# A change to a kernel

A Trainium2 kernel in Tile for eight cores. Each change is traced through the code before it is run; then its result is given, and at the end why.

## The inputs

From the reference program:

~~~python
D_MODEL = 1024
BATCH = 1
SEQ = 256
DEPTH = 2
MIX_A = 512
SGU_GROUPS = 4
SGU_DG = MIX_A // SGU_GROUPS
CHUNK = 128
N_Q_HEADS = 8
N_KV_HEADS = 2
HEAD_DIM = 64
GQ = N_Q_HEADS // N_KV_HEADS
MIX_B = N_Q_HEADS * HEAD_DIM
MIX_WIDTH = MIX_A + MIX_B
WINDOW = 128
BLOCK = 128
N_BUCKETS = 32
MAX_DISTANCE = 128
D_FF = 2816
IN_COLS = 2 * MIX_A + MIX_B + 2 * N_KV_HEADS * HEAD_DIM
EPS = 1e-6
NEG_INF = -1e30
kernel_name = "hybrid_sgu_swa_macaron_encoder"
_drawn_inputs = setup_float32
def setup_float32(seed: int = 0) -> dict:
    key = jax.random.key(0)
    ks = jax.random.split(key, 20)
    f = jnp.float32
    nrm = lambda k, shape, scale: jax.random.normal(k, shape, f) * scale
    gain = lambda k, shape: 1.0 + 0.05 * jax.random.normal(k, shape, f)
    return {
        "x": jax.random.normal(ks[0], (BATCH, SEQ, D_MODEL), f),
        "ffn1_norm": gain(ks[1], (DEPTH, D_MODEL)),
        "ffn1_w_in": nrm(ks[2], (DEPTH, D_MODEL, 2 * D_FF), D_MODEL ** -0.5),
        "ffn1_w_out": nrm(ks[3], (DEPTH, D_FF, D_MODEL), D_FF ** -0.5),
        "mix_norm": gain(ks[4], (DEPTH, D_MODEL)),
        "w_mix_in": nrm(ks[5], (DEPTH, D_MODEL, IN_COLS), D_MODEL ** -0.5),
        "sgu_norm": gain(ks[6], (DEPTH, MIX_A)),
        "sgu_w": nrm(ks[7], (DEPTH, SGU_GROUPS, CHUNK, CHUNK), 0.5 * CHUNK ** -0.5),
        "sgu_b": gain(ks[8], (DEPTH, SGU_GROUPS, CHUNK)),
        "q_norm": gain(ks[9], (DEPTH, HEAD_DIM)),
        "k_norm": gain(ks[10], (DEPTH, HEAD_DIM)),
        "sink": nrm(ks[11], (DEPTH, N_Q_HEADS), 0.5),
        "rel_bias": nrm(ks[12], (N_BUCKETS, N_Q_HEADS), 0.5),
        "w_mix_out": nrm(ks[13], (DEPTH, MIX_WIDTH, D_MODEL), MIX_WIDTH ** -0.5),
        "ffn2_norm": gain(ks[14], (DEPTH, D_MODEL)),
        "ffn2_w_in": nrm(ks[15], (DEPTH, D_MODEL, 2 * D_FF), D_MODEL ** -0.5),
        "ffn2_w_out": nrm(ks[16], (DEPTH, D_FF, D_MODEL), D_FF ** -0.5),
    }
def setup_float32(seed=0):
    import zlib
    import numpy as np
    out = dict(_drawn_inputs(seed))
    spreads = {}
    factors = {'sgu_norm': 3.929, 'q_norm': 8.0, 'k_norm': 8.0, 'sink': 8.0}
    for name, (base, spread) in spreads.items():
        noise = np.random.default_rng([zlib.crc32(name.encode()), seed]).standard_normal(out[name].shape)
        drawn = base * np.exp(spread * noise) if base else spread * noise
        out[name] = __import__('jax').numpy.asarray(drawn.astype(out[name].dtype))
    for name, factor in factors.items():
        out[name] = (out[name] * factor).astype(out[name].dtype)
    return out
def setup_inputs():
    return {k: jnp.asarray(v).astype(jnp.bfloat16) for k, v in setup_float32(0).items()}
~~~

## The kernel

This version passes the check below.

~~~python
import math
import ml_dtypes
import numpy as np
from concourse import mybir
import concourse.bass as bass
BF = mybir.dt.bfloat16
HF = mybir.dt.float16
F32 = mybir.dt.float32
A = mybir.AluOpType
AF = mybir.ActivationFunctionType
AX = mybir.AxisListType
ET = mybir.EngineType
G8 = [list(range(8))]
ALL = ("core_a", "core_b", "hbm")
D = 1024
EPS = 1e-6
GC = math.sqrt(2.0 / math.pi)
EHI = float(ml_dtypes.bfloat16(EPS / D))
ELO = float(ml_dtypes.bfloat16(EPS / D - EHI))
FF = ((1, 0), (2, 0), (1, 1), (2, 1))
def input_shard_spec():
    return {
        "ffn1_w_out": (None, ALL, None),
        "w_mix_out": (None, None, ALL),
        "mix_norm": (None, ALL),
        "ffn2_norm": (None, ALL),
        "sgu_norm": (None, ALL),
        "sgu_w": (None, ("core_a", "core_b"), None, None),
        "sgu_b": (None, ("core_a", "core_b"), None),
        "sink": (None, ALL),
        "rel_bias": (None, ALL),
    }
def _bucket(rel):
    nb, max_dist = 16, 128
    ret = (rel > 0).astype(np.int32) * nb
    n = np.abs(rel)
    me = nb // 2
    large = me + (np.log(np.maximum(n, 1).astype(np.float32) / me) / math.log(max_dist / me) * (nb - me)).astype(np.int32)
    large = np.minimum(large, nb - 1)
    return ret + np.where(n < me, n, large).astype(np.int32)
def _consts():
    c = np.zeros((33, 512), np.float32)
    t = np.arange(512) - 255
    b = _bucket(t)
    ok = np.abs(t) <= 128
    for i in range(512):
        c[b[i] if ok[i] else 32, i] = 1.0
    return c.astype(ml_dtypes.bfloat16)
def kernel(tc, ins, outs):
    nc = tc.nc
    PE, V, S, P = nc.tensor, nc.vector, nc.scalar, nc.gpsimd
    x, out = ins["x"], outs[0]
    const_d = nc.inline_tensor(_consts(), name="k_consts")
    vskew = nc.dram_tensor("vskew", [128, 512], BF, kind="Internal")
    with (
        tc.sbuf_pool(name="wp", bufs=1) as wp,
        tc.sbuf_pool(name="rp", bufs=1) as rp,
        tc.sbuf_pool(name="sb", bufs=1) as sb,
        tc.sbuf_pool(name="sb2", bufs=2) as sb2,
        tc.psum_pool(name="ps", bufs=1) as ps,
    ):
        pid = nc.sync.partition_id()
        S.preload_act_table_set("natural_log_exp_and_others")
        ra = {s: [rp.tile([128, 8, 128], HF, name=f"ra{s}{h}") for h in range(2)] for s in (0, 2, 3)}
        rcs = {s: [rp.tile([64, 8, 128], HF, name=f"rcs{s}{h}") for h in range(2)] for s in (1, 4)}
        rca = {s: [rp.tile([64, 8, 128], HF, name=f"rca{s}{h}") for h in range(2)] for s in (1, 4)}
        rh01 = [rp.tile([128, 8, 2, 128], HF, name=f"rh01{h}") for h in range(2)]
        rh2 = [rp.tile([96, 8, 128], HF, name=f"rh2{h}") for h in range(2)]
        rg = [[rp.tile([128, 8, 128], HF if s < 5 else BF, name=f"rg{s}{h}") for h in range(2)] for s in range(6)]
        rs = [[rp.tile([8, 128], BF, name=f"rs{s}{h}") for h in range(2)] for s in range(5)]
        shared = [t[:] for grp in (*ra.values(), *rcs.values(), *rca.values(), rh01, rh2, *rg, *rs) for t in grp]
        cst = wp.tile([33, 512], BF, name="cst")
        ident = wp.tile([128, 128], BF, name="ident")
        identh = wp.tile([128, 128], HF, name="identh")
        idhalf = wp.tile([128, 128], HF, name="idhalf")
        identf = wp.tile([128, 128], F32, name="identf")
        ones = wp.tile([128, 128], BF, name="ones")
        blk = wp.tile([128, 128], BF, name="blk")
        ehi = wp.tile([8, 128], BF, name="ehi")
        elo = wp.tile([8, 128], BF, name="elo")
        eps1 = wp.tile([128, 1], F32, name="eps1")
        eps2 = wp.tile([128, 1], F32, name="eps2")
        xa = [wp.tile([128, 1024], BF, name=f"xa{h}") for h in range(2)]
        xo = [wp.tile([128, 128], BF, name=f"xo{h}") for h in range(2)]
        grow = wp.tile([13, 128], BF, name="grow")
        gcol = wp.tile([128, 13], F32, name="gcol")
        wg, wu, wo = {}, {}, {}
        for f, l in FF:
            wg[f, l] = wp.tile([128, 8, 352], BF, name=f"wg{f}{l}")
            wu[f, l] = wp.tile([128, 8, 352], BF, name=f"wu{f}{l}")
            wo[f, l] = wp.tile([128, 3, 1024] if (f, l) != (2, 1) else [128, 3, 8, 128], BF, name=f"wo{f}{l}")
        wm = [wp.tile([128, 8, 384], BF, name=f"wm{l}") for l in range(2)]
        wmo = [wp.tile([64, 2, 8, 128], BF, name=f"wmo{l}") for l in range(2)]
        wsn = wp.tile([128, 2, 128], BF, name="wsn")
        wsT = [wp.tile([128, 128], BF, name=f"wsT{l}") for l in range(2)]
        brow = wp.tile([1, 2, 128], BF, name="brow")
        gqr = wp.tile([2, 64], BF, name="gqr")
        gkr = wp.tile([2, 64], BF, name="gkr")
        gqk2 = wp.tile([2, 2, 64], F32, name="gqk2")
        gqkc = wp.tile([128, 2], F32, name="gqkc")
        gs = wp.tile([128, 2, 64], BF, name="gs")
        snk = wp.tile([128, 2], BF, name="snk")
        relc = wp.tile([33, 1], BF, name="relc")
        bias = [[wp.tile([128, 258], BF, name=f"bias{l}{h}") for h in range(2)] for l in range(2)]
        vb16 = wp.tile([128, 512], BF, name="vb16")
        wz = vb16
        zz = [wp.tile([128, 256], HF, name=f"zz{h}") for h in range(2)]
        wq = []
        def pbank(shape, dt, name, tag):
            n = 2048 // (4 if dt == F32 else 2)
            t = ps.tile([128, n], dt, name=name, tag=tag)
            v = t[0 : shape[0], 0 : math.prod(shape[1:])]
            return v if len(shape) == 2 else v.rearrange("p (a b) -> p a b", b=shape[2])
        def dep(a, b):
            tc.add_manual_dep(a.ins, b.ins.name, mybir.DependencyInfo(mybir.DependencyClass.Sync, mybir.DependencyReason.DATA), reason="pace")
        debt = [0.0]
        def release(us, inst=None):
            debt[0] += us
            while wq and debt[0] > 0:
                c, fn = wq.pop(0)
                debt[0] -= c
                i = fn()
                if inst is not None:
                    dep(i, inst)
        def ld_in(f, l):
            w = ins[f"ffn{f}_w_in"][l, :, :]
            def one(t, o, c):
                return 1.08, lambda: nc.sync.dma_start(out=t[f, l][:, 4 * c : 4 * c + 4, :], in_=w[512 * c : 512 * c + 512, bass.ds(pid * 352 + o, 352)].rearrange("(r p) c -> p r c", p=128))
            wq.extend([one(wg, 0, 0), one(wg, 0, 1), one(wu, 2816, 0), one(wu, 2816, 1)])
        def ld_out(f, l):
            w = ins[f"ffn{f}_w_out"][l, :, :]
            t = wo[f, l]
            for k in range(3):
                n = (128, 128, 96)[k]
                if (f, l) == (2, 1):
                    s = w[:, bass.ds(pid * 128, 128)].rearrange("(r q) d -> r q d", q=352)[:, 128 * k : 128 * k + n, :].rearrange("r p d -> p r d")
                    wq.append((1.4, lambda s=s, n=n, k=k: nc.sync.dma_start(out=t[0:n, k, :, :], in_=s)))
                else:
                    s = w[128 * k : 128 * k + n, :] if f == 1 else w[bass.ds(pid * 352 + 128 * k, n), :]
                    wq.append((0.75, lambda s=s, n=n, k=k: nc.sync.dma_start(out=t[0:n, k, :], in_=s)))
        def ld_mix(l):
            w = ins["w_mix_in"][l, :, :]
            offs = [1024 + 64 * pid, 1536 + 64 * (pid // 4), 64 * pid, 512 + 64 * pid, 576 + 64 * pid - 128 * (pid % 2), 1664 + 64 * (pid // 4)]
            def one(i, o):
                return 0.73, lambda: nc.sync.dma_start(out=wm[l][:, :, 64 * i : 64 * i + 64], in_=w[:, bass.ds(o, 64)].rearrange("(r p) c -> p r c", p=128))
            wq.extend(one(i, o) for i, o in enumerate(offs))
            v = ins["w_mix_out"][l, :, :]
            for i in range(2):
                wq.append((0.73, lambda i=i: nc.sync.dma_start(out=wmo[l][:, i, :, :], in_=v[512 * i : 512 * i + 512, :].rearrange("(r p) d -> p r d", p=64))))
        with tc.manual_schedule(engines={ET.PE, ET.DVE, ET.Activation, ET.Pool, ET.SP}):
            ld_in(1, 0)
            ld_out(1, 0)
            ld_mix(0)
            for f, l in ((2, 0), (1, 1)):
                ld_in(f, l)
                ld_out(f, l)
            ld_mix(1)
            ld_in(2, 1)
            ld_out(2, 1)
            nc.sync.dma_start(out=xa[0][:], in_=x[0, 0:128, :])
            S.dma_start(out=xa[1][:], in_=x[0, 128:256, :])
            S.dma_start(out=grow[0:8, :], in_=ins["ffn1_norm"][0, :].rearrange("(s p) -> s p", p=128))
            S.dma_start(out=cst[:], in_=const_d[:, :])
            S.dma_start(out=relc[0:32, :], in_=ins["rel_bias"][:, :])
            S.dma_start(out=grow[9:11, :], in_=ins["mix_norm"][:, :])
            S.dma_start(out=grow[11:13, :], in_=ins["ffn2_norm"][:, :])
            release(4.2)
            for h in range(2):
                nc.sync.dma_start(out=xo[h][:], in_=x[0, 128 * h : 128 * h + 128, bass.ds(pid * 128, 128)])
            nc.sync.dma_start(out=grow[8:9, :], in_=ins["ffn1_norm"][1:2, bass.ds(pid * 128, 128)])
            release(2.2)
            P.memset(identf[:], 0.0)
            P.affine_select(out=identf[:], in_=identf[:], compare_op=A.not_equal, fill=1.0, base=0, pattern=[[-1, 128]], channel_multiplier=1)
            P.dma_start(out=gqr[:], in_=ins["q_norm"][:, :])
            P.dma_start(out=gkr[:], in_=ins["k_norm"][:, :])
            V.memset(wz[:], 0.0)
            V.memset(ones[:], 1.0)
            V.memset(eps1[:], EPS)
            V.memset(eps2[:], EPS * EPS)
            V.memset(relc[32:33, :], -1.0e30)
            V.tensor_copy(ident[:], identf[:])
            V.memset(blk[:], 0.0)
            V.memset(blk[0:64, 0:64], 1.0 / 64)
            V.memset(blk[64:128, 64:128], 1.0 / 64)
            V.memset(ehi[:], EHI)
            V.memset(elo[:], ELO)
            for h in range(2):
                V.memset(zz[h][:, 128:256], 0.0)
            V.tensor_copy(identh[:], identf[:])
            V.tensor_scalar(out=idhalf[:], in0=identf[:], scalar1=0.5, scalar2=None, op0=A.mult)
            with tc.collective(replica_groups=G8, shared_outs=shared, sems=len(shared)) as cc:
                sem_i = [0]
                def xchg(dst, src, **kw):
                    s = cc.sems[sem_i[0]]
                    sem_i[0] += 1
                    inc = cc.remote_dma_broadcast_einops(dst, src, remote_sem=s, **kw)
                    cc.wait_inc(s, inc, acquire=[dst])
                def a2a(dst, src):
                    xchg(dst[:], src[:], rearrange="R p S f -> S p R f")
                def ag(dst, src, pat="R p f -> S p R f"):
                    xchg(dst[:], src[:], repeat=pat)
                xin, rows, ss0 = [None, None], [None, None], [None, None]
                xold, xg = [None, None], [None, None]
                xin0 = [wp.tile([128, 8, 128], HF, name=f"xin0{h}") for h in range(2)]
                def init_half(h):
                    pt = pbank([128, 8, 128], BF, name=f"pt{h}", tag=("o0", "o1")[h])
                    for r in range(8):
                        PE.transpose(pt[:, r, :], xa[h][:, 128 * r : 128 * r + 128], ident[:])
                    sq = sb.tile([128, 1024], BF, name="sq0", tag="sq0")
                    ss0[h] = sb.tile([128, 1], F32, name="ss0", tag=f"ss0{h}")
                    S.activation(sq[:], xa[h][:], AF.Square, accum_out=ss0[h][:])
                    if h == 0:
                        pgc = pbank([128, 8], BF, name="pgc", tag="st")
                        PE.transpose(pgc[:], grow[0:8, :], ident[0:8, 0:8])
                        V.tensor_copy(gcol[:, 0:8], pgc[:])
                    for c in range(2):
                        V.tensor_tensor(out=xin0[h][:, 4 * c : 4 * c + 4, :], in0=pt[:, 4 * c : 4 * c + 4, :], in1=gcol[:, 4 * c : 4 * c + 4].unsqueeze(2).to_broadcast([128, 4, 128]), op=A.mult)
                    xin[h] = xin0[h]
                pend = [[], []]
                def warm(tag, n, c=512):
                    t = pbank([128, 512], F32, name="warm", tag=tag)
                    for _ in range(n):
                        PE.matmul(t[:, 0:c], ident[:], wz[:, 0:c], start=True, stop=True)
                NEXT = {9: 11, 11: 8, 8: 10, 10: 12}
                def flush(h, n=9):
                    for _ in range(n):
                        if pend[h]:
                            pend[h].pop(0)()
                def bc_mm(h, o):
                    if rows[h] is None:
                        PE.matmul(o, ss0[h][:].to_broadcast([128, 128]), identf[:], start=True, stop=True)
                    else:
                        PE.matmul(o, ones[0:8, :], rows[h][:], start=True, stop=True)
                def rstd1(src, name, scale, eps):
                    t = sb.tile([128, src.shape[-1]], F32, name="ln" + name, tag="ln" + name)
                    S.activation(t[:], src, AF.Ln, scale=scale, bias=eps[:])
                    return t
                def rstd2(o, t):
                    S.activation(o, t[:], AF.Exp, scale=-0.5)
                def rstd(o, src, name, scale, eps):
                    rstd2(o, rstd1(src, name, scale, eps))
                def ffn_in(h, f, l, mid=lambda: None):
                    xi, g_w, u_w = xin[h], wg[f, l], wu[f, l]
                    cols = [(0, 128), (128, 256), (256, 352)]
                    pg = pbank([128, 2, 128], F32, name="pg", tag="g")
                    pg2 = pbank([96, 128], F32, name="pg2", tag="t")
                    pu = pbank([128, 2, 128], F32, name="pu", tag="u")
                    pu2 = pbank([96, 128], F32, name="pu2", tag="u2")
                    def mm(o, w, c):
                        for r in range(8):
                            PE.matmul(o, w[:, r, c[0] : c[1]], xi[:, r, :], start=(r == 0), stop=(r == 7))
                    mm(pg[:, 0, :], g_w, cols[0])
                    if len(pend[1 - h]) == 3:
                        flush(1 - h, 2)
                    pbc = pbank([128, 128], F32, name="pbc", tag="st")
                    bc_mm(h, pbc[:])
                    ibc = sb2.tile([128, 128], HF, name="ibc", tag=f"ibc{h}")
                    rstd(ibc[:], pbc[:], "bc", 1.0 / D, eps1)
                    mm(pg[:, 1, :], g_w, cols[1])
                    mm(pg2[:], g_w, cols[2])
                    if len(pend[1 - h]) == 1:
                        flush(1 - h)
                    mm(pu[:, 0, :], u_w, cols[0])
                    mm(pu[:, 1, :], u_w, cols[1])
                    mm(pu2[:], u_w, cols[2])
                    gg = sb2.tile([128, 3, 128], HF, name="gg", tag="gg")
                    ee = sb.tile([128, 3, 128], F32, name="ee", tag="ee")
                    sl = sb2.tile([128, 3, 128], HF, name="sl", tag="sl")
                    uu = sb.tile([128, 3, 128], HF, name="uu", tag="uu")
                    hh = sb2.tile([128, 3, 128], HF, name="hh", tag="hh")
                    parts = [(128, slice(0, 2)), (96, slice(2, 3))]
                    def bc(n, k):
                        return ibc[0:n, :].unsqueeze(1).to_broadcast([n, k.stop - k.start, 128])
                    for n, k in parts:
                        V.tensor_tensor(out=gg[0:n, k, :], in0=(pg if k.start == 0 else pg2[:].unsqueeze(1))[:, :, :], in1=bc(n, k), op=A.mult)
                    for n, k in parts:
                        S.activation(ee[0:n, k, :], gg[0:n, k, :], AF.Exp, scale=-1.0)
                    for n, k in parts:
                        S.activation(ee[0:n, k, :], ee[0:n, k, :], AF.Ln, bias=1.0)
                    for n, k in parts:
                        S.activation(sl[0:n, k, :], ee[0:n, k, :], AF.Exp, scale=-1.0)
                    for n, k in parts:
                        if k.start:
                            mid()
                        V.tensor_tensor(out=uu[0:n, k, :], in0=(pu if k.start == 0 else pu2[:].unsqueeze(1))[:, :, :], in1=bc(n, k), op=A.mult)
                        V.tensor_tensor(out=sl[0:n, k, :], in0=sl[0:n, k, :], in1=gg[0:n, k, :], op=A.mult)
                        V.tensor_tensor(out=hh[0:n, k, :], in0=sl[0:n, k, :], in1=uu[0:n, k, :], op=A.mult)
                    return hh
                def ffn_out(h, f, l, st, mid):
                    hh = hhs[h]
                    w = wo[f, l]
                    o0 = pbank([128, 4, 128], F32, name="o0", tag="o0")
                    o1 = pbank([128, 4, 128], F32, name="o1", tag="o1")
                    for k in range(3):
                        n = (128, 128, 96)[k]
                        for d in range(8):
                            o = (o0, o1)[d // 4]
                            PE.matmul(o[:, d % 4, :], w[0:n, k, 128 * d : 128 * d + 128], hh[0:n, k, :], start=(k == 0 and d % 4 == 0), stop=(k == 2 and d % 4 == 3))
                        if k == 1:
                            mid()
                    po = sb.tile([128, 8, 128], HF, name="po", tag=f"po{h}")
                    V.tensor_copy(po[:, 0:4, :], o0[:])
                    ev = S.activation(po[:, 4:8, :], o1[:], AF.Copy)
                    a2a(ra[st][h], po)
                    release(3.2, ev)
                def finish_half(h, st, red, gi):
                    xs = sb.tile([128, 128], HF, name="xs", tag=f"xs{h}")
                    V.scalar_tensor_tensor(out=xs[:], in0=red[:], scalar=gcol[:, gi : gi + 1], in1=xg[h][:], op0=A.mult, op1=A.add)
                    ag(rg[st][h], xs)
                    xn = sb2.tile([128, 128], F32, name="xn", tag=f"xold{h}")
                    V.tensor_tensor(out=xn[:], in0=red[:], in1=xold[h][:], op=A.add)
                    sq = sb.tile([128, 128], BF, name="sq", tag=f"sq{h}")
                    S.activation(sq[:], xn[:], AF.Square)
                    xold[h] = xn
                    return sq
                def stats(h, st, sq, gi):
                    xn = xold[h]
                    prow = pbank([1, 128], F32, name="prow", tag="st")
                    PE.matmul(prow[:], ones[:, 0:1], sq[:], start=True, stop=True)
                    row = sb.tile([1, 128], BF, name="row", tag=f"row{h}")
                    ev = S.activation(row[:], prow[:], AF.Copy)
                    ag(rs[st][h], row, "R p f -> S (R p) f")
                    if h == 1 and st in (0, 1, 3, 4):
                        release(4.5, ev)
                    if gi != 12:
                        ng = NEXT[gi]
                        xg[h] = sb2.tile([128, 128], F32, name="xgn", tag=f"xg{h}")
                        P.tensor_scalar(out=xg[h][:], in0=xn[:], scalar1=gcol[:, ng : ng + 1], scalar2=None, op0=A.mult)
                    else:
                        pxt = pbank([128, 128], F32, name="pxt", tag="st")
                        PE.transpose(pxt[:], xn[:], identf[:])
                        xg[h] = sb2.tile([128, 128], F32, name="xT", tag=f"xg{h}")
                        V.tensor_copy(xg[h][:], pxt[:])
                    xin[h], rows[h] = rg[st][h], rs[st][h]
                def reduce_to_next(h, st, gi):
                    box = []
                    def part1():
                        red = pbank([128, 128], F32, name="red", tag="red")
                        for s in range(8):
                            PE.matmul(red[:], idhalf[:], ra[st][h][:, s, :], start=(s == 0), stop=(s == 7))
                        box.append(finish_half(h, st, red, gi))
                    return [part1, lambda: stats(h, st, box[0], gi)]
                hhs = [None, None]
                def do_ffn(f, l, st, gi, extra=()):
                    for h in range(2):
                        flush(h)
                        hhs[h] = ffn_in(h, f, l, lambda: flush(1 - h, 1))
                        if extra:
                            extra.pop(0)()
                        ffn_out(h, f, l, st, lambda: flush(1 - h))
                        if extra:
                            extra.pop(0)()
                        pend[h] = reduce_to_next(h, st, gi)
                def do_last():
                    f, l, st = 2, 1, 5
                    w = wo[f, l]
                    for h in range(2):
                        flush(h)
                        hh = ffn_in(h, f, l)
                        xchg(rh01[h][:], hh[:, 0:2, :], repeat="R p k f -> S p R k f")
                        xchg(rh2[h][:], hh[0:96, 2, :], repeat="R p f -> S p R f")
                    for h in range(2):
                        red = pbank([128, 128], F32, name="fin", tag=("o0", "o1")[h])
                        for k in range(3):
                            for r in range(8):
                                lt = rh01[h][:, r, k, :] if k < 2 else rh2[h][:, r, :]
                                PE.matmul(red[:], lt, w[0 : (128, 128, 96)[k], k, r, :], start=(k == 0 and r == 0), stop=(k == 2 and r == 7))
                        xs = sb.tile([128, 128], BF, name="xsf", tag=f"xsf{h}")
                        V.scalar_tensor_tensor(out=xs[:], in0=red[:], scalar=0.5, in1=xg[h][:], op0=A.mult, op1=A.add)
                        ag(rg[st][h], xs)
                        nc.sync.dma_start(out=out[0, 128 * h : 128 * h + 128, :], in_=rg[st][h][:].rearrange("p a b -> p (a b)"))
                def do_mix(l, st, gi):
                    pqk, pz, pzu, sm, sqk, qkT, vbt, iv, ibc, pexp, den, psc, red = ([None] * 2 for _ in range(13))
                    tt, sg, yy, rv = ([None] * 2 for _ in range(4))
                    V_ = (128, slice(0, 128))
                    U_ = (64, slice(128, 256))
                    VU = (128, slice(0, 256))
                    def head(h):
                        s = sm[h]
                        PE.matmul(s[:, 128:129], rows[h][:], ones[0:8, 0:1], start=True, stop=True)
                        bc_mm(h, s[:, 0:128])
                        iv[h] = sb.tile([128, 1], F32, name="iv", tag=f"iv{h}")
                        ibc[h] = sb.tile([128, 128], HF, name="ibcm", tag=f"ibc{h}")
                        a = rstd1(s[:, 128:129], f"iv{h}", 1.0 / D, eps1)
                        c = rstd1(s[:, 0:128], f"bc{h}", 1.0 / D, eps1)
                        rstd2(iv[h][:], a)
                        rstd2(ibc[h][:], c)
                    def proj(h):
                        pqk[h] = pbank([128, 256], F32, name="pqk", tag=("g", "u")[h])
                        pz[h] = pbank([128, 192], F32, name="pz", tag=("u2", "t")[h])
                        pzu[h] = pbank([64, 128], F32, name="pzu", tag=("t", "u2")[h])
                        sm[h] = pbank([128, 132], F32, name="sm", tag=("o0", "o1")[h])
                        xi, w, s = xin[h], wm[l], sm[h]
                        if h:
                            head(h)
                        for r in range(8):
                            PE.matmul(pqk[h][:, 0:128], w[:, r, 0:128], xi[:, r, :], start=(r == 0), stop=(r == 7))
                        sqk[h] = sb.tile([128, 128], BF, name="sqk", tag=f"sqk{h}")
                        S.activation(sqk[h][:], pqk[h][:, 0:128], AF.Square)
                        for r in range(4):
                            PE.matmul(pz[h][:, 0:192], xi[:, r, :], w[:, r, 192:384], start=(r == 0), stop=False)
                        if not h:
                            head(h)
                        q = pqk[h][:, 128:256]
                        PE.matmul(q, ehi[:], rows[h][:], start=True, stop=False)
                        PE.matmul(q, elo[:], rows[h][:], start=False, stop=False)
                        PE.matmul(q, blk[:], sqk[h][:], start=False, stop=True)
                        for r in range(4, 8):
                            PE.matmul(pz[h][:, 0:192], xi[:, r, :], w[:, r, 192:384], start=False, stop=(r == 7))
                        for r in range(8):
                            PE.matmul(pzu[h][:], w[:, r, 128:192], xi[:, r, :], start=(r == 0), stop=(r == 7))
                    def norms(h):
                        rqk = sb.tile([128, 128], F32, name="rqk", tag=f"rqk{h}")
                        qkT[h] = sb.tile([64, 2, 128], HF, name="qkT", tag=f"qkT{h}")
                        rstd(rqk[:], pqk[h][:, 128:256], f"qk{h}", 1.0, eps2)
                        V.scalar_tensor_tensor(out=qkT[h][:, 1, :], in0=pqk[h][64:128, 0:128], scalar=gqkc[64:128, l : l + 1], in1=rqk[64:128, :], op0=A.mult, op1=A.mult)
                        V.tensor_tensor(out=qkT[h][:, 0, :], in0=pqk[h][0:64, 0:128], in1=rqk[0:64, :], op=A.mult)
                    def zv(h):
                        V.tensor_scalar(out=zz[h][:, 0:128], in0=pz[h][:, 0:128], scalar1=iv[h][:], scalar2=None, op0=A.mult)
                        tt[h] = sb.tile([128, 256], F32, name="z2", tag=f"z2{h}")
                        sg[h] = sb.tile([128, 256], HF, name="sg", tag=f"sg{h}")
                        yy[h] = sb.tile([128, 256], HF, name="y", tag=f"y{h}")
                    def zu(h):
                        V.tensor_tensor(out=zz[h][0:64, 128:256], in0=pzu[h][:], in1=ibc[h][0:64, :], op=A.mult)
                    def vb(h):
                        vbt[h] = sb.tile([128, 64], HF, name="vbt", tag=f"vbt{h}")
                        V.tensor_scalar(out=vbt[h][:], in0=pz[h][:, 128:192], scalar1=iv[h][:], scalar2=None, op0=A.mult)
                    def z2(h, p):
                        n, c = p
                        S.activation(tt[h][0:n, c], zz[h][0:n, c], AF.Square, scale=math.sqrt(0.044715))
                    def z3(h, p):
                        n, c = p
                        V.scalar_tensor_tensor(out=tt[h][0:n, c], in0=tt[h][0:n, c], scalar=1.0, in1=zz[h][0:n, c], op0=A.add, op1=A.mult)
                    def e1(h, p):
                        n, c = p
                        S.activation(tt[h][0:n, c], tt[h][0:n, c], AF.Exp, scale=-2.0 * GC)
                    def e2(h, p):
                        n, c = p
                        S.activation(tt[h][0:n, c], tt[h][0:n, c], AF.Ln, bias=1.0)
                    def e3(h, p):
                        n, c = p
                        S.activation(sg[h][0:n, c], tt[h][0:n, c], AF.Exp, scale=-1.0)
                    def gl(h, p):
                        n, c = p
                        V.tensor_tensor(out=yy[h][0:n, c], in0=sg[h][0:n, c], in1=zz[h][0:n, c], op=A.mult)
                    ssvs, vns = [None] * 2, [None] * 2
                    def ssv(h):
                        y = yy[h]
                        ssvs[h] = sb.tile([128, 1], F32, name="ssv", tag=f"ssv{h}")
                        junk = sb.tile([128, 128], BF, name="junk", tag="junk")
                        V.scalar_tensor_tensor(out=junk[:], in0=y[:, 0:128], scalar=1.0, in1=y[:, 0:128], op0=A.mult, op1=A.mult, accum_out=ssvs[h][:])
                    def rvs(h):
                        rv[h] = sb.tile([128, 1], F32, name="rv", tag=f"rv{h}")
                        rstd2(rv[h][:], rstd1(ssvs[h][:], f"rv{h}", 1.0 / 128, eps1))
                    def vn(h):
                        vns[h] = sb.tile([128, 64], HF, name="vn", tag=f"vn{h}")
                        V.scalar_tensor_tensor(out=vns[h][:], in0=yy[h][:, 0:64], scalar=rv[h][:], in1=gs[:, l, :], op0=A.mult, op1=A.mult)
                    psgs = [None] * 2
                    def gate(h):
                        psg = psgs[h] = pbank([64, 128], F32, name="psg", tag="st")
                        PE.matmul(psg[:], ones[0:1, 0:64], brow[:, l, :], start=True, stop=False)
                        PE.matmul(psg[:], vns[h][:], wsT[l][:], start=False, stop=True)
                    def gate2(h):
                        cs = sb.tile([64, 128], HF, name="cs", tag=f"cs{h}")
                        V.tensor_tensor(out=cs[:], in0=psgs[h][:], in1=yy[h][0:64, 128:256], op=A.mult)
                        ag(rcs[st][h], cs)
                    def att_b(h):
                        psc[h] = pbank([128, 257], F32, name="psc", tag=("red", "g")[h])
                        PE.matmul(psc[h][:], ident[:], bias[l][h][:, 0:257], start=True, stop=False)
                    def scores(h):
                        for b in range(2):
                            PE.matmul(psc[h][:, 128 * b : 128 * b + 128], qkT[h][:, 0, :], qkT[b][:, 1, :], start=False, stop=(b == 1))
                    def att_s(h):
                        nm = sb.tile([128, 1], F32, name="nm", tag=f"nm{h}")
                        V.tensor_reduce(out=nm[:], in_=psc[h][:], axis=AX.X, op=A.min)
                        pexp[h] = sb.tile([128, 257], HF, name="pexp", tag=f"pexp{h}")
                        den[h] = sb.tile([128, 1], F32, name="den", tag=f"den{h}")
                        S.activation(pexp[h][:], psc[h][:], AF.Exp, bias=nm[:], scale=-1.0, accum_out=den[h][:])
                    pn, ppT, pT = [None] * 2, [None] * 2, [None] * 2
                    def att_n(h):
                        rden = sb.tile([128, 1], F32, name="rden", tag=f"rden{h}")
                        V.reciprocal(rden[:], den[h][:])
                        pn[h] = sb.tile([128, 256], HF, name="pn", tag=f"pn{h}")
                        V.tensor_scalar(out=pn[h][:], in0=pexp[h][:, 0:256], scalar1=rden[:], scalar2=None, op0=A.mult)
                        ppT[h] = pbank([128, 2, 128], HF, name="ppT", tag=("t", "u")[h])
                        for b in range(2):
                            PE.transpose(ppT[h][:, b, :], pn[h][:, 128 * b : 128 * b + 128], identh[:])
                    def att_t(h):
                        pT[h] = sb.tile([128, 2, 128], HF, name="pT", tag=f"pT{h}")
                        V.tensor_copy(pT[h][:], ppT[h][:])
                        pao = pbank([64, 128], F32, name="pao", tag=("o0", "o1")[h])
                        for b in range(2):
                            PE.matmul(pao[:], vbt[b][:], pT[h][:, b, :], start=(b == 0), stop=(b == 1))
                        return pao
                    def att_o(h, pao):
                        ca = sb.tile([64, 128], HF, name="ca", tag=f"ca{h}")
                        V.tensor_copy(ca[:], pao[:])
                        ag(rca[st][h], ca)
                    def mout(h, i):
                        if red[h] is None:
                            red[h] = pbank([128, 128], F32, name="redm", tag=("red", "o1")[h])
                            first = True
                        else:
                            first = False
                        src = (rcs, rca)[i][st][h]
                        for r in range(8):
                            PE.matmul(red[h][:], wmo[l][:, i, r, :], src[:, r, :], start=(first and r == 0), stop=(not first and r == 7))
                    def tail(h):
                        box = []
                        return [lambda: box.append(finish_half(h, st, red[h], gi)), lambda: stats(h, st, box[0], gi)]
                    flush(0)
                    proj(0)
                    norms(0)
                    flush(1)
                    zv(0)
                    zu(0)
                    vb(0)
                    z2(0, VU)
                    z3(0, VU)
                    e1(0, VU)
                    e2(0, VU)
                    e3(0, VU)
                    gl(0, VU)
                    ssv(0)
                    att_b(0)
                    att_b(1)
                    warm("st", 6)
                    proj(1)
                    norms(1)
                    rvs(0)
                    zv(1)
                    vn(0)
                    z2(1, V_)
                    scores(0)
                    scores(1)
                    gate(0)
                    warm("o0", 5)
                    att_s(0)
                    att_s(1)
                    zu(1)
                    z3(1, V_)
                    vb(1)
                    e1(1, V_)
                    z2(1, U_)
                    att_n(0)
                    att_n(1)
                    gate2(0)
                    e2(1, V_)
                    z3(1, U_)
                    p0 = att_t(0)
                    e3(1, V_)
                    e1(1, U_)
                    p1 = att_t(1)
                    att_o(0, p0)
                    e2(1, U_)
                    gl(1, V_)
                    ssv(1)
                    e3(1, U_)
                    att_o(1, p1)
                    rvs(1)
                    gl(1, U_)
                    vn(1)
                    mout(0, 0)
                    warm("g", 10, 128)
                    mout(0, 1)
                    gate(1)
                    gate2(1)
                    pend[0] = tail(0)
                    flush(0, 1)
                    mout(1, 1)
                    flush(0)
                    warm("g", 6, 128)
                    mout(1, 0)
                    pend[1] = tail(1)
                    flush(1, 1)
                def setup_bias():
                    pv = pbank([128, 512], F32, name="pv", tag="red")
                    PE.matmul(pv[:], relc[:].to_broadcast([33, 128]), cst[:], start=True, stop=True)
                    S.activation(vb16[:], pv[:], AF.Copy, scale=-1.0)
                    P.dma_start(out=brow[:], in_=ins["sgu_b"][:, 0, :].unsqueeze(0))
                    P.dma_start(out=snk[:], in_=ins["sink"].rearrange("l o -> o l").partition_broadcast(128).rearrange("p o l -> p (o l)"))
                    P.dma_start(out=wsn[:], in_=ins["sgu_w"][:, 0, :, :].rearrange("l p q -> p l q"))
                    P.dma_start(out=gs[:], in_=ins["sgu_norm"][:, :].partition_broadcast(128))
                    P.dma_start(out=vskew[:, :], in_=vb16[:])
                    for h in range(2):
                        P.dma_start(out=bias[0][h][:, 0:256], in_=bass.AP(vskew, 255 - 128 * h, [[511, 128], [1, 256]]))
                    for i in range(2):
                        V.scalar_tensor_tensor(out=gqk2[:, i, :], in0=gqr[:], scalar=-0.125, in1=gkr[:], op0=A.mult, op1=A.mult)
                pset = []
                def setup_res():
                    px = pbank([128, 528], BF, name="px", tag="red")
                    PE.transpose(px[:, 512:525], grow[:], ident[0:13, 0:13])
                    for h in range(2):
                        PE.transpose(px[:, 128 * h : 128 * h + 128], xo[h][:], ident[:])
                    for l in range(2):
                        PE.transpose(px[:, 256 + 128 * l : 384 + 128 * l], wsn[:, l, :], ident[:])
                    pq = pbank([128, 2], F32, name="pq", tag="t")
                    PE.transpose(pq[:], gqk2[:].rearrange("l a b -> l (a b)"), identf[0:2, 0:2])
                    V.tensor_copy(gcol[:, 8:13], px[:, 520:525])
                    V.tensor_copy(gqkc[:], pq[:])
                    pset.append(px)
                def setup_mix():
                    px = pset[0]
                    for h in range(2):
                        xold[h] = sb2.tile([128, 128], F32, name=f"xold{h}", tag=f"xold{h}")
                        V.tensor_copy(xold[h][:], px[:, 128 * h : 128 * h + 128])
                        xg[h] = sb2.tile([128, 128], F32, name=f"xg{h}", tag=f"xg{h}")
                        V.tensor_scalar(out=xg[h][:], in0=px[:, 128 * h : 128 * h + 128], scalar1=gcol[:, 9:10], scalar2=None, op0=A.mult)
                    for l in range(2):
                        V.tensor_copy(wsT[l][:], px[:, 256 + 128 * l : 384 + 128 * l])
                    for h in range(2):
                        V.tensor_copy(bias[1][h][:, 0:256], bias[0][h][:, 0:256])
                        for l in range(2):
                            V.tensor_scalar(out=bias[l][h][:, 256:257], in0=snk[:, l : l + 1], scalar1=-1.0, scalar2=None, op0=A.mult)
                warm("red", 4)
                init_half(0)
                init_half(1)
                setup_bias()
                release(3)
                do_ffn(1, 0, 0, 9, extra=[setup_res, setup_mix])
                do_mix(0, 1, 11)
                do_ffn(2, 0, 2, 8)
                do_ffn(1, 1, 3, 10)
                do_mix(1, 4, 12)
                do_last()
~~~

## The check

Each version is built for the chip and then run in the instruction-level simulator with its race detector on. The run must end, and the outputs must be finite and agree with the reference within bounds. A version can fail by a data race, a semaphore race, a deadlock, NaN or inf, wrong values, a read of memory that it has not written, or a refusal by the build. The simulator fills memory that was never written with NaN and refuses most reads of bytes that still belong to an earlier tile. Tile gives a tile its slot at its first write; tiles of one tag take their slots in the order in which the code first writes them, while other ready work may be reordered; a deadlock over slots is found when the kernel is built.

## Change 1, to the kernel above

~~~diff
--- before.py
+++ after.py
@@ -428,9 +428,9 @@
                     def z2(h, p):
                         n, c = p
                         S.activation(tt[h][0:n, c], zz[h][0:n, c], AF.Square, scale=math.sqrt(0.044715))
-                    def z3(h, p):
+                    def z3(h, p, E=V):
                         n, c = p
-                        V.scalar_tensor_tensor(out=tt[h][0:n, c], in0=tt[h][0:n, c], scalar=1.0, in1=zz[h][0:n, c], op0=A.add, op1=A.mult)
+                        E.scalar_tensor_tensor(out=tt[h][0:n, c], in0=tt[h][0:n, c], scalar=1.0, in1=zz[h][0:n, c], op0=A.add, op1=A.mult)
                     def e1(h, p):
                         n, c = p
                         S.activation(tt[h][0:n, c], tt[h][0:n, c], AF.Exp, scale=-2.0 * GC)
@@ -440,9 +440,9 @@
                     def e3(h, p):
                         n, c = p
                         S.activation(sg[h][0:n, c], tt[h][0:n, c], AF.Exp, scale=-1.0)
-                    def gl(h, p):
+                    def gl(h, p, E=V):
                         n, c = p
-                        V.tensor_tensor(out=yy[h][0:n, c], in0=sg[h][0:n, c], in1=zz[h][0:n, c], op=A.mult)
+                        E.tensor_tensor(out=yy[h][0:n, c], in0=sg[h][0:n, c], in1=zz[h][0:n, c], op=A.mult)
                     ssvs, vns = [None] * 2, [None] * 2
                     def ssv(h):
                         y = yy[h]
@@ -488,6 +488,7 @@
                     def att_t(h):
                         pT[h] = sb.tile([128, 2, 128], HF, name="pT", tag=f"pT{h}")
                         V.tensor_copy(pT[h][:], ppT[h][:])
+                    def att_p(h):
                         pao = pbank([64, 128], F32, name="pao", tag=("o0", "o1")[h])
                         for b in range(2):
                             PE.matmul(pao[:], vbt[b][:], pT[h][:, b, :], start=(b == 0), stop=(b == 1))
@@ -542,34 +543,40 @@
                     vb(1)
                     e1(1, V_)
                     z2(1, U_)
+                    z3(1, U_, P)
                     att_n(0)
                     att_n(1)
+                    warm("o0", 4, 128)
+                    e2(1, V_)
+                    att_t(0)
                     gate2(0)
-                    e2(1, V_)
-                    z3(1, U_)
-                    p0 = att_t(0)
+                    att_t(1)
                     e3(1, V_)
                     e1(1, U_)
-                    p1 = att_t(1)
+                    p0 = att_p(0)
+                    p1 = att_p(1)
+                    warm("g", 4, 128)
+                    gl(1, V_)
                     att_o(0, p0)
                     e2(1, U_)
-                    gl(1, V_)
                     ssv(1)
+                    att_o(1, p1)
                     e3(1, U_)
-                    att_o(1, p1)
                     rvs(1)
-                    gl(1, U_)
+                    gl(1, U_, P)
                     vn(1)
                     mout(0, 0)
-                    warm("g", 10, 128)
+                    warm("g", 6, 128)
+                    gate(1)
+                    warm("g", 3, 128)
                     mout(0, 1)
-                    gate(1)
-                    gate2(1)
                     pend[0] = tail(0)
                     flush(0, 1)
+                    gate2(1)
                     mout(1, 1)
+                    warm("g", 3, 128)
                     flush(0)
-                    warm("g", 6, 128)
+                    warm("g", 3, 128)
                     mout(1, 0)
                     pend[1] = tail(1)
                     flush(1, 1)
~~~

### Trace

1. The diff, in order.
 - `z3` and `gl` take `E=V`, so the engine can be Pool. They touch `tt` (F32), `zz`, `sg` and `yy` (fp16), all SBUF.
 - `att_t` is split. `att_t` keeps the copy `ppT` to `pT`; the new `att_p` allocates `pao` (tags o0, o1), runs its two matmuls and returns it.
 - `z3(1, U_, P)` moves ahead of `att_n(0)`.
 - `warm("o0", 4, 128)` is added after `att_n(1)`; `e2(1, V_)` and `att_t(0)` move ahead of `gate2(0)`.
 - `att_p(0)` and `att_p(1)` follow `e1(1, U_)`, then `warm("g", 4, 128)`; `gl(1, V_)` goes ahead of `att_o(0, p0)`, and `att_o(1, p1)` ahead of `e3(1, U_)`.
 - `gl(1, U_, P)` runs on Pool.
 - The tail becomes: warm 6, `gate(1)` (tag st), warm 3, `mout(0, 1)`, `tail(0)` first part, `gate2(1)`, `mout(1, 1)`, warm 3, `flush(0)`, warm 3, `mout(1, 0)`.

2. Are the Pool operands legal? `z3` reads and writes `tt[1][0:64, 128:256]` and reads `zz[1][0:64, 128:256]`. `gl` reads `sg` and `zz` and writes `yy` at the same place. The tiles come from `sb` and `wp`, which are SBUF pools. The Trainium skill's PSUM page bars GpSimd from PSUM, and none of these is in PSUM. Both start at partition 0, and the scalar is the immediate 1.0. The GPSIMD page lists elementwise add and multiply as slower there, not forbidden. For the three-operand `scalar_tensor_tensor` on Pool the skill does not say; the passing code only shows `P.tensor_scalar`. No printed line forbids it, so a small build risk remains.

3. Does `z3(1, U_, P)` read written data? Writers: `zu(1)` on V puts `zz[1][0:64, 128:256]`; `z2(1, U_)` on ACT puts `tt[1][0:64, 128:256]`. Both stand above it in the code. The next reader is `e1(1, U_)`, below it. Tile records read and write dependences per access and emits the semaphores across engines, so V to Pool, ACT to Pool and Pool to ACT are covered. The neighbouring V_ half, columns 0:128, is disjoint. This holds.

4. Does `gl(1, U_, P)` race with the V reads of `yy[1]`? `ssv(1)` and `vn(1)` read columns 0:128 and 0:64, written by `gl(1, V_)` on V. Pool writes rows 0:64 of columns 128:256, which only `gate2(1)` reads, later in the code. Its inputs are `sg` from `e3(1, U_)`, two calls earlier, and `zz` from `zu(1)`. In the second layer `zu(1)` overwrites `zz`, which is a tracked write after Pool's read. No two Pool instructions here hand data to each other; each passes through ACT in between, so the skill's warning about Q7 cores does not bite.

5. Names and values after the split. `att_t(0)` and `att_t(1)` set `pT[0]`, `pT[1]`, both before `att_p(0)`. `vbt[0]` and `vbt[1]` are made by `vb(0)` and `vb(1)`, earlier still. `att_p` holds the `return pao`, so `p0` and `p1` are tiles. `gl(1, V_)` comes after `e3(1, V_)`, and `ssv(1)` after it. `rvs(1)` follows `ssv(1)`, and `vn(1)` follows `rvs(1)`. Every value precedes its reader.

6. Tag o0, one slot: `sm[0]`, last read by `head(0)` and its Ln; then `warm("o0", 5)`; then `warm("o0", 4, 128)`; then `pao` of half 0, read by `att_o(0, p0)`. Each new first write follows the last access of its predecessor in code order. Tag o1: `sm[1]`, then `pao` of half 1, read by `att_o(1, p1)`, then `red[1]` at `mout(1, 1)`. In order as well.

7. Tag g: `pqk[0]`, read by `norms(0)`; `psc[1]`, whose last readers are the min and the Exp of `att_s(1)`; then warm with 4, 6, 3, 3 and 3 matmuls. The first warm comes after `att_s(1)`. No g tile stays open across them. The warm matmuls read `wz`, that is `vb16`, written in setup. Each has `start=True, stop=True` in its own bank, so the Trainium skill's zero region, one 2 KiB bank, touches no open group of another bank.

8. Does the open group `red[0]` suffer from `gate(1)` between `mout(0, 0)` and `mout(0, 1)`? The first eight matmuls begin with start at r=0 in tag red. `gate(1)` writes tag st, and the warms write g. The last eight of `mout(0, 1)` accumulate in red and stop at r=7. Other banks' start flags leave its bits alone. For `red[1]` in o1, the matmuls between its two parts are `prow` in st and warms in g, and in the second layer also the transpose into `pxt` in st. Both sums are whole.

9. Can tag st deadlock? Sequence: `warm("st", 6)`, `psg` of `gate(0)`, read by `gate2(0)`; `psg` of `gate(1)`, read by `gate2(1)`; then `prow` inside `flush(0)`. Between `gate(1)` and `gate2(1)` run `mout(0, 1)` and `finish_half(0)`; the latter allocates xs, xn and sq in SBUF and nothing in st. `gate2(1)` is ahead of `flush(0)`, so the slot comes free before `prow` wants it. In the second layer (gi 12), `pxt` also comes after `prow` and its row copy.

10. Does the changed order of exchanges make cores wait on each other? Sequence before: rcs0, rca0, rca1, rcs1, rg0. Now: rcs0, rca0, rca1, rg0, rcs1. `sem_i` counts calls, so each core gives the same index to the same exchange, and each semaphore serves one. rg0 needs `red[0]`, that is rcs0 and rca0 only, both sent earlier. rcs1 needs `gate(1)`, whose `vn(1)` depends on nothing received in this mix after its input. `mout(1, 0)` is still the reader of rcs1, after `gate2(1)`. Even if a Pool wait held the Pool queue at each exchange, every send stands before its wait in one common order. No cycle arises.

11. PE order: `gate(1)` waits on `vn(1)` before `mout(0, 1)`. V reaches `vn(1)` after `att_o(1, p1)`, which needs `att_p(1)`, already issued earlier on PE. V meets `finish_half(0)` only after that. This closes too.

12. Weighing: no fault on data, slots, banks or semaphores. The riskiest new access is Pool's write of `yy[1]` read by `gate2(1)` on V, closed by Tile's tracked dependence with `gl(1, U_, P)` ahead of `gate2(1)`. What is left is the builder's acceptance of Pool's `scalar_tensor_tensor`, against which no printed line speaks. The forecast is a pass.

Verdict before the run: it passes the check (chance of passing: 80 in 100).

### Result

The version was refused by the build.

~~~text
ValueError: I-772: Engine Pool is invalid for TensorScalarPtr instruction. Must be DVE. A scalar_tensor_tensor runs only on the Vector engine (DVE), and the compiler refuses the program. Use nc.vector.scalar_tensor_tensor
~~~

## Trying a fix

The build message says that a `scalar_tensor_tensor` (its TensorScalarPtr instruction) is invalid on engine Pool and must be on DVE, the Vector engine. Steps 2 and 12 of the trace named this very risk, the builder's acceptance of Pool's `scalar_tensor_tensor`, and weighed it too lightly. The call is `z3(1, U_, P)`, whose `E` becomes `P`.

~~~diff
--- before.py
+++ after.py
@@ -429,7 +429,7 @@
                         n, c = p
                         S.activation(tt[h][0:n, c], zz[h][0:n, c], AF.Square, scale=math.sqrt(0.044715))
-                    def z3(h, p, E=V):
+                    def z3(h, p):
                         n, c = p
-                        E.scalar_tensor_tensor(out=tt[h][0:n, c], in0=tt[h][0:n, c], scalar=1.0, in1=zz[h][0:n, c], op0=A.add, op1=A.mult)
+                        V.scalar_tensor_tensor(out=tt[h][0:n, c], in0=tt[h][0:n, c], scalar=1.0, in1=zz[h][0:n, c], op0=A.add, op1=A.mult)
                     def e1(h, p):
                         n, c = p
@@ -544,5 +544,5 @@
                     e1(1, V_)
                     z2(1, U_)
-                    z3(1, U_, P)
+                    z3(1, U_)
                     att_n(0)
                     att_n(1)
~~~

All `z3` calls now issue on Vector, which the message demands, and the call keeps its new place after `zu(1)` and `z2(1, U_)` and before `e1(1, U_)`. The Vector queue waits there on ACT's Square, which needs nothing from later Vector work. `gl(1, U_, P)` stays on Pool as a plain `tensor_tensor` multiply in SBUF. The remaining risk is a second refusal or a fault in the reordered tail that the build error hid; both look small. Chance of passing: 86 in 100.

The patched version passed the check.

The pass confirms that the build accepts `z3(1, U_)` on Vector and `gl(1, U_, P)` on Pool, and that the reordered tail runs clean; the patched version was not run on a chip. The patch cures the fault. It gives up the overlap of `z3` on Pool with Vector work, and `att_n(0)` now queues behind it. By the code, the call could also stand just before `e1(1, U_)`.

## Why change 1 failed

The rule is on the instruction and its engine, and it comes from the build's message: a `scalar_tensor_tensor` runs only on the Vector engine. SBUF placement, start partition and the immediate scalar play no part in it. Before the change these lines were protected because `z3` named `V` in its body, so no call could choose another engine. The `gl` call on Pool is a `tensor_tensor`, which the patched version keeps there.

On a chip. The build refuses this version, so no program exists and nothing reaches a chip.

The trace in hindsight. Step 2 went wrong. It checked memory, start partition and the immediate, then wrote "No printed line forbids it" and left the operation itself as "a small build risk". It noted that the passing code shows only `P.tensor_scalar`, in `stats`; that is another operation, with one tensor input, and no precedent for `z3`. Silence was counted toward acceptance.

The printed code gave a hint, not a proof: every `scalar_tensor_tensor` before the change is issued as `V.scalar_tensor_tensor`, in `finish_half`, `do_last`, `norms`, `z3`, `ssv`, `vn` and `setup_bias`, while Pool's only elementwise arithmetic there is `P.tensor_scalar`. The Trainium skill's GPSIMD page names `TENSOR_TENSOR` on that engine, which supports `gl` and not `z3`.

Step 12 left this acceptance as the one open point, but repeated the weighing of step 2 with "against which no printed line speaks" and so forecast a pass.

To carry over. When a change moves an instruction to another engine, check that the engine accepts that very operation, apart from memory and ordering: `scalar_tensor_tensor` is accepted only on the Vector engine, even with every operand in SBUF.
